# A change to a kernel

A Trainium2 kernel in Tile for eight cores. Each change is traced through the code before it is run; then its result is given, and at the end why.

## The inputs

From the reference program:

~~~python
D_MODEL = 1024
BATCH = 1
SEQ = 512
DEPTH = 2
GRID_W = 64
ROPE_THETA = 10000.0
Q_BLOCK = 128
CHUNK = 128
LN_EPS = 1e-5
A_HEADS = 4
A_QK_DIM = 32
A_V_DIM = 64
A_WIDTH = A_HEADS * A_V_DIM
B_HEADS = 8
B_KV_HEADS = 2
B_HEAD_DIM = 64
B_GROUP = B_HEADS // B_KV_HEADS
B_WIDTH = B_HEADS * B_HEAD_DIM
C_GROUPS = 4
C_GROUP_DIM = 64
C_WIDTH = C_GROUPS * C_GROUP_DIM
MIX_WIDTH = A_WIDTH + B_WIDTH + C_WIDTH
A_QK_COLS = A_HEADS * 2 * A_QK_DIM
B_KV_COLS = B_KV_HEADS * B_HEAD_DIM
IN_SPLITS = (A_QK_COLS, A_QK_COLS, A_WIDTH, B_WIDTH, B_KV_COLS, B_KV_COLS, C_WIDTH, C_WIDTH)
IN_COLS = sum(IN_SPLITS)
IN_OFFSETS = tuple(int(o) for o in np.cumsum(IN_SPLITS)[:-1])
FFN_HIDDEN = -(-8 * D_MODEL // (3 * 256)) * 256
DEEPNORM_ALPHA = (2 * DEPTH) ** 0.25
DEEPNORM_BETA = (8 * DEPTH) ** -0.25
kernel_name = 'hymba_style_diffattn_gqa_axial_gmlp_deepnorm_encoder'
_drawn_inputs = setup_float32
def setup_float32(seed: int = 0) -> dict:
    key = jax.random.key(0)
    ks = jax.random.split(key, 20)
    nrm = jax.random.normal
    f32 = jnp.float32
    def gain(k, shape):
        return 1.0 + 0.02 * nrm(k, shape, f32)
    def bias(k, shape):
        return 0.02 * nrm(k, shape, f32)
    return {
        'x': nrm(ks[0], (BATCH, SEQ, D_MODEL), f32),
        'w_in': nrm(ks[1], (DEPTH, D_MODEL, IN_COLS), f32) * D_MODEL ** -0.5,
        'w_out': nrm(ks[2], (DEPTH, MIX_WIDTH, D_MODEL), f32) * (MIX_WIDTH ** -0.5 * DEEPNORM_BETA),
        'lam_qk': 0.1 * nrm(ks[3], (DEPTH, 4, A_QK_DIM), f32),
        'a_subln_g': gain(ks[4], (DEPTH, A_V_DIM)),
        'b_q_norm_g': gain(ks[5], (DEPTH, B_HEAD_DIM)),
        'b_k_norm_g': gain(ks[6], (DEPTH, B_HEAD_DIM)),
        'c_ln_g': gain(ks[7], (DEPTH, C_WIDTH)),
        'c_ln_b': bias(ks[8], (DEPTH, C_WIDTH)),
        'c_w_s': nrm(ks[9], (DEPTH, C_GROUPS, CHUNK, CHUNK), f32) * CHUNK ** -0.5,
        'c_b_s': gain(ks[10], (DEPTH, C_GROUPS, CHUNK)),
        'ln1_g': gain(ks[11], (DEPTH, D_MODEL)),
        'ln1_b': bias(ks[12], (DEPTH, D_MODEL)),
        'w_gate': nrm(ks[13], (DEPTH, D_MODEL, FFN_HIDDEN), f32) * D_MODEL ** -0.5,
        'w_up': nrm(ks[14], (DEPTH, D_MODEL, FFN_HIDDEN), f32) * D_MODEL ** -0.5,
        'w_down': nrm(ks[15], (DEPTH, FFN_HIDDEN, D_MODEL), f32) * (FFN_HIDDEN ** -0.5 * DEEPNORM_BETA),
        'ln2_g': gain(ks[16], (DEPTH, D_MODEL)),
        'ln2_b': bias(ks[17], (DEPTH, D_MODEL)),
    }
def setup_float32(seed=0):
    import zlib
    import numpy as np
    out = dict(_drawn_inputs(seed))
    spreads = {}
    factors = {'lam_qk': 4.083,
     'a_subln_g': 8.0,
     'b_q_norm_g': 8.0,
     'b_k_norm_g': 8.0,
     'c_ln_g': 8.0,
     'c_ln_b': 8.0,
     'c_b_s': 8.0}
    for name, (base, spread) in spreads.items():
        noise = np.random.default_rng([zlib.crc32(name.encode()), seed]).standard_normal(out[name].shape)
        drawn = base * np.exp(spread * noise) if base else spread * noise
        out[name] = __import__('jax').numpy.asarray(drawn.astype(out[name].dtype))
    for name, factor in factors.items():
        out[name] = (out[name] * factor).astype(out[name].dtype)
    return out
def setup_inputs():
    return {k: jnp.asarray(v).astype(jnp.bfloat16) for k, v in setup_float32(0).items()}
~~~

## The kernel

This version passes the check below. Parts that the changes do not touch are left out, as marked.

~~~python
import math
import numpy as np
import concourse.bass as bass
import concourse.tile as tile
from concourse import mybir
BF = mybir.dt.bfloat16
F32 = mybir.dt.float32
ACT = mybir.ActivationFunctionType
ALU = mybir.AluOpType
AX = mybir.AxisListType
GROUPS = [list(range(8))]
ALL8 = ("core_a", "core_b", "hbm")
# ... lines 13 to 53 left out
def kernel(tc, ins, outs):
# ... lines 55 to 57 left out
    ins = {k: v[:] for k, v in ins.items()}
# ... lines 59 to 61 left out
    with ExitStack() as st:
        P = st.enter_context(tc.sbuf_pool(name="per", bufs=1))
        W = st.enter_context(tc.sbuf_pool(name="wrk", bufs=1))
        PS = st.enter_context(tc.psum_pool(name="ps", bufs=1))
        def bank(b, name, shape, dt=F32):
            return PS.tile(shape, dt, name=name, tag="bank%d" % b)
        SYNC = mybir.DependencyInfo(mybir.DependencyClass.Sync, mybir.DependencyReason.DATA)
        queue = []
        def load(dst, src, after=None, depth=2):
            i = nc.sync.dma_start(out=dst, in_=src)
            if after is not None:
                tc.add_manual_dep(i.ins, after.ins.name, SYNC, reason="load window")
            if len(queue) >= depth:
                tc.add_manual_dep(i.ins, queue[-depth].ins.name, SYNC, reason="load depth")
# ... lines 76 to 80 left out
        xr = P.tile([64, 1024], BF, name="xr")
        nc.sync.dma_start(out=xr[:], in_=ins["x"][0])
        mats = P.tile([128, 6, 128], BF, name="mats")
        nc.scalar.dma_start(out=mats[:], in_=mat_d[:])
        tab = P.tile([128, 257], F32, name="tab")
        nc.scalar.dma_start(out=tab[:], in_=tab_d[bass.ds(nc.scalar.partition_id(), 1), :, :].rearrange("o p f -> (o p) f"))
        wi, wo, wg, wu, wd = [], [], [], [], []
        for l in range(2):
            wi.append(P.tile([128, 8, 2048], BF, name="wi%d" % l, tag="wi"))
            wo.append(P.tile([128, 8, 1024], BF, name="wo%d" % l, tag="wo"))
# ... lines 91 to 97 stand in the diff
        wsr = P.tile([64, 2, 4, 128], BF, name="wsr")
        kall = P.tile([65, 6, 8, 64], BF, name="kall")
        vall = P.tile([128, 4, 384], BF, name="vall")
        call = P.tile([128, 4, 256], BF, name="call")
        qA = P.tile([65, 4, 2, 64], BF, name="qA")
        qB = P.tile([65, 8, 64], BF, name="qB")
        def load_in(l, c0, c1, after=None, depth=2):
            s_ = ins["w_in"][l].rearrange("(k p) c -> p k c", p=128)
            load(wi[l][:, :, c0:c1], s_[:, :, c0:c1], after, depth)
        def load_wout(l, after=None):
            for h in range(4):
                load(wo[l][:, 2 * h:2 * h + 2, :], ins["w_out"][l, 256 * h:256 * h + 256].rearrange("(k p) c -> p k c", p=128), after)
                after = None
        def load_gu(l, after=None):
            for h in range(2):
                for (w, nm) in ((wg, "w_gate"), (wu, "w_up")):
                    load(w[l][:, 4 * h:4 * h + 4, :],
                         ins[nm][l, 512 * h:512 * h + 512].rearrange("(k p) c -> p k c", p=128), after)
                    after = None
        def load_down(l):
            load(wd[l][:, 0:2, :], ins["w_down"][l, 0:256].rearrange("(k p) c -> p k c", p=128))
            load(wd[l][0:96, 2, :], ins["w_down"][l, 256:352])
# ... lines 120 to 124 left out
        nc.sync.dma_start(out=wsr[:], in_=ins["c_w_s"].rearrange("l g p q -> p l g q"))
        load_in(0, 512, 768, depth=3)
        nc.sync.dma_start(out=cgb[:, 0], in_=ins["c_ln_g"].unsqueeze(0).broadcast_to([64, 2, 256]))
        nc.sync.dma_start(out=cgb[:, 1], in_=ins["c_ln_b"].unsqueeze(0).broadcast_to([64, 2, 256]))
        bsv = ins["c_b_s"].rearrange("l (j h) p -> h l j p", h=2)
        for h in range(2):
            nc.sync.dma_start(out=bsr[64 * h:64 * h + 64], in_=bsv[h].unsqueeze(0).broadcast_to([64, 2, 2, 64]))
        load_in(0, 1792, 2048, depth=3)
        load_in(0, 1536, 1792)
# ... lines 134 to 143 stand in the diff
        nc.gpsimd.memset(qA[:], 0.0)
        nc.gpsimd.memset(kall[64:65], 1.0)
        ident, alphaI, bones, perm = mats[:, 0, :], mats[:, 1, :], mats[:, 2, :], mats[:, 5, :]
        ones = P.tile([128, 64], BF, name="ones")
        nc.vector.memset(ones[:], 1.0)
        onesm = P.tile([128, 128], BF, name="onesm")
        nc.vector.memset(onesm[:], 1.0 / 1024)
        epsc = P.tile([128, 1], F32, name="epsc")
        nc.vector.memset(epsc[:], EPS)
        pxt = bank(0, "pxt", [128, 8, 64], BF)
        for k in range(8):
            nc.tensor.transpose(pxt[:, k, :], xr[:, 128 * k:128 * k + 128], ident[0:64, 0:64])
        xT = P.tile([128, 8, 64], BF, name="xT_in")
        nc.vector.tensor_copy(xT[:], pxt[:])
        xlo = None
        lp = P.tile([128, 2, 2, 32], F32, name="lp")
        lamv = lamr[:].rearrange("p l (a b) d -> p l a b d", b=2)
        for l in range(2):
            nc.gpsimd.tensor_mul(lp[:, l], lamv[:, l, :, 0, :], lamv[:, l, :, 1, :])
        tb = tab[:, 0:256].rearrange("p (w t) -> p w t", w=4)
        CK, SK, CQ, SQ, gA, nlam = [], [], [], [], [], []
        for l in range(2):
            CK.append(P.tile([128, 3, 64], F32, name="ck%d" % l))
# ... lines 167 to 189 stand in the diff
                                     bg[:, pi, 2 + l:3 + l].unsqueeze(2).broadcast_to([128, 4, 64]))
        tables(0)
        def setup_rest():
            tables(1)
            ls = P.tile([128, 2, 2], F32, name="ls")
            nc.vector.reduce_sum(ls[:], lp[:], axis=AX.X)
            le = P.tile([128, 2, 2], F32, name="le")
            nc.scalar.activation(le[:], ls[:], ACT.Exp)
            for l in range(2):
                lam_init = 0.8 - 0.6 * math.exp(-0.3 * l)
                ga = P.tile([128, 1], F32, name="ga%d" % l)
                nc.vector.tensor_scalar_mul(ga[:], bg[:, 0, l:l + 1], 1.0 - lam_init)
                gA.append(ga)
                nl = P.tile([128, 1], F32, name="nl%d" % l)
                nc.vector.tensor_sub(nl[:], le[:, l, 1:2], le[:, l, 0:1])
                nc.vector.tensor_scalar_add(nl[:], nl[:], -lam_init)
# ... lines 206 to 213 stand in the diff
        def spatial_weights(l, b):
            pw = bank(b, "pw%d" % l, [128, 4, 4, 64], BF)
            for g in range(4):
                for a_ in range(4):
                    nc.tensor.transpose(pw[:, a_, g, :], wrep[:, l, g, a_, :], ident[0:64, 0:64])
            nc.scalar.activation(wsm[l][:], pw[:], ACT.Copy, scale=tab[:, 256:257])
        def rstd(dst, src, scale, parts):
            nc.scalar.activation(dst, src, ACT.Ln, bias=epsc[parts], scale=scale)
            nc.scalar.activation(dst, dst, ACT.Exp, scale=-0.5)
# ... lines 223 to 248 stand in the diff
        def remainder(z, xh, g0, b0, eng):
            xf = W.tile([128, 8, 64], F32, name="xf")
            for k in range(8):
                eng.tensor_scalar(xf[:, k, :], z[:, k, :], vecT[:, g0 + k:g0 + k + 1],
                                  vecT[:, b0 + k:b0 + k + 1], ALU.mult, ALU.add)
            xl = W.tile([128, 8, 64], BF, name="xl", bufs=2)
            eng.tensor_sub(xl[:], xf[:], xh[:])
# ... lines 256 to 266 stand in the diff
                nc.gpsimd.tensor_scalar(self.sq[:], self.sq[:], 0.044715, 1.0, ALU.mult, ALU.add)
                nc.gpsimd.tensor_mul(self.xc[:], self.sq[:], self.xc[:])
            def sigmoid(self):
                nc.scalar.activation(self.e[:], self.xc[:], ACT.Exp, scale=-2.0 * math.sqrt(2.0 / math.pi))
# ... lines 271 to 277 stand in the diff
            last = l == 1
            pk = bank(0, "pk", [128, 3, 64])
            kc = (256, 384, 1280)
            for j in range(3):
                for k in range(8):
                    nc.tensor.matmul(pk[:, j, :], wl[:, k, kc[j]:kc[j] + 128], xT[:, k, :],
                                     start=(k == 0 and j == 0), stop=(k == 7), skip_group_check=True)
            pqa = bank(3, "pqa", [128, 2, 64])
            for j in range(2):
                for k in range(8):
                    nc.tensor.matmul(pqa[:, j, :], wl[:, k, 128 * j:128 * j + 128], xT[:, k, :],
                                     start=(k == 0 and j == 0), stop=(k == 7), skip_group_check=True)
            kb = W.tile([128, 3, 64], BF, name="kb")
            nc.scalar.copy(kb[:], pk[:])
            ksq = W.tile([128, 64], BF, name="ksq")
            nc.scalar.activation(ksq[:], pk[:, 2, :], ACT.Square)
# ... lines 294 to 299 left out
            pqb = bank(5, "pqb", [128, 4, 64])
# ... lines 301 to 316 left out
            for h in range(2):
                s = slice(64 * h, 64 * h + 64)
                nc.vector.tensor_mul(ksend[:, 4 + h, :], t3[s, :], rk[s, :])
            pra = bank(4, "pra", [128, 2, 64])
            nc.tensor.matmul(pra[:], perm, qba[:], start=True, stop=True)
            u1a = W.tile([128, 2, 64], F32, name="u1a")
            nc.vector.tensor_mul(u1a[:], pqa[:], CK[l][:, 0:2, :])
            u2a = W.tile([128, 2, 64], F32, name="u2a")
            nc.vector.tensor_mul(u2a[:], pra[:], SK[l][:, 0:2, :])
            for h in range(2):
                for c in range(2):
                    s = slice(64 * h + 32 * c, 64 * h + 32 * c + 32)
                    nc.vector.tensor_add(qA[32 * c:32 * c + 32, h::2, c, :], u1a[s], u2a[s])
            pv = bank(0, "pv", [64, 384])
            def proj_v():
                for k in range(8):
                    nc.tensor.matmul(pv[:, 0:256], xT[:, k, :], wl[:, k, 512:768],
# ... lines 334 to 344 stand in the diff
            nc.scalar.activation(qsq[:], pqb[:], ACT.Square)
            prb = bank(6, "prb", [128, 4, 64])
# ... lines 347 to 367 stand in the diff
            ug = W.tile([128, 2, 64], F32, name="ug")
            gc = Gelu("gc", pcv[:], [64, 256], cg[:])
            gu_ = Gelu("gu", pu[:], [128, 2, 64], ug[:])
            def proj_cv():
                for k in range(8):
                    nc.tensor.matmul(pcv[:], xT[:, k, :], wl[:, k, 1792:2048], start=(k == 0), stop=(k == 7))
            def proj_u():
                for j in range(2):
                    for k in range(8):
                        nc.tensor.matmul(pu[:, j, :], wl[:, k, 1536 + 128 * j:1664 + 128 * j], xT[:, k, :],
                                         start=(k == 0 and j == 0), stop=(k == 7), skip_group_check=True)
# ... lines 379 to 409 stand in the diff
                    for v in range(4):
                        nc.tensor.matmul(rt[64:65, 128 * v:128 * v + 128], nmx[:, 4 * grp + v:4 * grp + v + 1], ident,
                                         start=True, stop=True)
                    if grp == 0:
                        nc.scalar.copy(qA[64:65], rt[64:65, :])
                    else:
                        nc.vector.tensor_copy(qB[64:65], rt[64:65, :])
# ... lines 417 to 420 left out
                csend = W.tile([64, 256], BF, name="csend")
                def cv_stats():
                    nc.vector.bn_stats(cst[:], cg[:])
                    nc.vector.bn_aggr(cmv[:], cst[:])
                    rstd(crs[:], cmv[:, 1:2], 1.0, slice(0, 64))
                def cv_norm():
                    nc.vector.tensor_scalar(cn[:], cg[:], cmv[:, 0:1], crs[:], ALU.subtract, ALU.mult)
                    nc.gpsimd.tensor_mul(cn[:], cn[:], cgb[:, 0, l, :])
# ... lines 429 to 450 stand in the diff
                    s2 = bank(s2b[grp, kt], "s2", [128, 512])
                    for h in range(nh):
                        rhs = qA[:, h, :, :] if grp == 0 else qB[:, 4 * h:4 * h + 4, :]
                        keys = kall[:, 4 * grp + h, :, :].rearrange("p r t -> p (r t)")[:, kt::4]
                        nc.tensor.matmul(s2[:, w * h:w * h + w], keys, rhs, start=True, stop=True)
                    pe = W.tile([128, 512], BF, name="pe", bufs=6)
                    nc.scalar.activation(pe[:], s2[:], ACT.Exp, scale=SCALE[grp])
                    pes[grp, kt] = pe
                def gather(grp, kt):
                    po, pe = pos[grp], pes[grp, kt]
                    for i in range(2):
                        for par in range(2):
                            o = po[64 * par:64 * par + 64, 128 * i:128 * i + 128]
                            if grp == 0:
                                hc = 64 * (2 * i + par)
                                rhs = pe[:].rearrange("p (h c) -> p h c", h=4)[:, 2 * i + par, :]
                            else:
                                hc = 256 + 64 * i
                                rhs = pe[:].rearrange("p (g a b t) -> p g a b t", g=2, a=2, b=2)[:, i, :, par, :]
                            nc.tensor.matmul(o, vall[:, kt, hc:hc + 64], rhs, start=(kt == 0 and i == 0),
                                             stop=(kt == 3), skip_group_check=True)
                    for par in range(2):
                        if grp == 0:
                            rhs = pe[:].rearrange("p (i b c) -> p i b c", i=2, b=2)[:, :, par, :]
                        else:
# ... lines 476 to 553 stand in the diff
                        for t in range(4):
                            o = 64 * (g % 2)
                            nc.tensor.matmul(pcm[o:o + 64, g // 2, :], call[:, t, 64 * g:64 * g + 64],
# ... lines 557 to 571 stand in the diff
            with tc.collective(replica_groups=GROUPS, shared_outs=[t_[:] for t_ in xa], sems=3) as cc:
                incs = []
                for p, (a, b) in enumerate(PC):
                    for k in range(a, b):
                        nc.vector.scalar_tensor_tensor(xh[:, k, :], yc[:, k, :], vecT[:, g0 + k:g0 + k + 1], rs[:],
                                                       ALU.mult, ALU.mult)
                    incs.append(cc.remote_dma_broadcast_einops(
                        xa[p][:], xh[:, a:b, :].rearrange("p k t -> p (k t)"),
                        remote_sem=cc.sems[p], repeat="R p f -> S p R f"))
                z = W.tile([128, 8, 64], F32, name="z")
                nc.vector.tensor_mul(z[:], yc[:], bc(rs))
                xl = remainder(z, xh, g0, b0, nc.vector)
                ws = (wg[l], wu[l])
                pcb = bank(7, "pcb", [128, 3, 2])
                cb = W.tile([128, 3, 2], F32, name="cb")
                for ht in range(3):
                    n = HID[ht]
                    for gu in range(2):
                        for k in range(8):
                            nc.tensor.matmul(pcb[:n, ht, gu:gu + 1], ws[gu][:, k, 128 * ht:128 * ht + n],
                                             vecTb[:, b0 + k:b0 + k + 1], start=(k == 0), stop=(k == 7))
                nc.vector.tensor_copy(cb[:, 0:2], pcb[:, 0:2])
                nc.vector.tensor_copy(cb[0:96, 2], pcb[0:96, 2])
                pgu = [[bank(2 * ht + gu, "pgu", [128, 512]) for gu in range(2)] for ht in range(3)]
                hid = []
                for p, (a, b) in enumerate(PC):
                    cc.wait_inc(cc.sems[p], incs[p], acquire=[xa[p][:]])
                    for ht in range(3):
                        n = HID[ht]
                        for gu in range(2):
                            for k in range(a, b):
# ... lines 603 to 613 stand in the diff
                nc.scalar.activation(sg[:n, :], pgu[ht][0][:n, :], ACT.Silu, bias=cb[:n, ht, 0:1])
                hd = W.tile([128, 512], BF, name="hd", bufs=3)
                nc.vector.scalar_tensor_tensor(hd[:n, :], pgu[ht][1][:n, :], cb[:n, ht, 1:2], sg[:n, :], ALU.add, ALU.mult)
                hid.append(hd)
            lnexp()
            if not last:
                load_in(1, 256, 512, gate_mm)
                load_in(1, 0, 256)
                load_in(1, 1280, 1536)
                load_in(1, 768, 1024)
                load_in(1, 1024, 1280)
# ... lines 625 to 633 stand in the diff
            def fl(t_):
                return t_[:].rearrange("p s m t -> p s (m t)")
            with tc.collective(replica_groups=GROUPS, shared_outs=[fl(t_) for t_ in rcvb], sems=3) as cc:
# ... lines 637 to 643 stand in the diff
                                             start=(ht == 0), stop=(ht == 2))
                        dst = snd[p][:, :, m - a, :]
                        s_ = pd[:].rearrange("p (s t) -> p s t", s=8)
                        if m == 7:
                            nc.scalar.copy(dst[:, 0:4], s_[:, 0:4])
                            nc.vector.tensor_copy(dst[:, 4:8], s_[:, 4:8])
                        elif m % 2 == 0:
                            nc.scalar.copy(dst, s_)
                        else:
                            nc.vector.tensor_copy(dst, s_)
                    incs.append(cc.remote_dma_broadcast_einops(fl(rcvb[p]), fl(snd[p]), remote_sem=cc.sems[p],
# ... lines 655 to 671 stand in the diff
            if not last:
                xlo = remainder(z, xT, g0, b0, nc.gpsimd)
        fo = P.tile([64, 1024], BF, name="fo")
        fa = [P.tile([64, 8, 512], BF, name="fa%d" % h, tag="wi" if h else "wo") for h in range(2)]
        with tc.collective(replica_groups=GROUPS, shared_outs=[f[:] for f in fa], sems=2) as cc:
            inc = []
            for h in range(2):
                pf = bank(h, "pf", [64, 512], BF)
                for k in range(4):
                    nc.tensor.transpose(pf[:, 128 * k:128 * k + 128], xT[:, 4 * h + k, :], ident)
                (nc.scalar.copy if h == 0 else nc.vector.tensor_copy)(fo[:, 512 * h:512 * h + 512], pf[:])
                inc.append(cc.remote_dma_broadcast_einops(fa[h][:], fo[:, 512 * h:512 * h + 512], remote_sem=cc.sems[h],
                                                          repeat="R p f -> S p R f"))
            for h in range(2):
                cc.wait_inc(cc.sems[h], inc[h], acquire=[fa[h][:]])
# ... lines 687 to 689 left out
~~~

## The check

Each version is built for the chip and then run in the instruction-level simulator with its race detector on. The run must end, and the outputs must be finite and agree with the reference within bounds. A version can fail by a data race, a semaphore race, a deadlock, NaN or inf, wrong values, a read of memory that it has not written, or a refusal by the build. The simulator fills memory that was never written with NaN and refuses most reads of bytes that still belong to an earlier tile. Tile gives a tile its slot at its first write; tiles of one tag take their slots in the order in which the code first writes them, while other ready work may be reordered; a deadlock over slots is found when the kernel is built.

## Change 1, to the kernel above

~~~diff
--- before.py
+++ after.py
@@ -91,7 +91,10 @@
             wg.append(P.tile([128, 8, 352], BF, name="wg%d" % l))
             wu.append(P.tile([128, 8, 352], BF, name="wu%d" % l))
             wd.append(P.tile([128, 3, 1024], BF, name="wd%d" % l))
-        vec = P.tile([72, 128], BF, name="vec")
+        vec = P.tile([64, 128], BF, name="vec")
+        vecs = P.tile([6, 64], BF, name="vecs")
+        for i, nm in enumerate(("a_subln_g", "b_q_norm_g", "b_k_norm_g")):
+            nc.scalar.dma_start(out=vecs[2 * i:2 * i + 2, :], in_=ins[nm])
         lamr = P.tile([128, 2, 4, 32], BF, name="lamr")
         cgb = P.tile([64, 2, 2, 256], BF, name="cgb")
         bsr = P.tile([128, 2, 2, 64], BF, name="bsr")
@@ -134,10 +137,7 @@
         load_wout(0)
         load_gu(0)
         load_down(0)
-        nc.gpsimd.memset(vec[64:72, :], 0.0)
         lnexp()
-        for i, nm in enumerate(("a_subln_g", "b_q_norm_g", "b_k_norm_g")):
-            nc.scalar.dma_start(out=vec[64 + 2 * i:66 + 2 * i, 0:64], in_=ins[nm])
         for i, nm in enumerate(("ln1_g", "ln1_b", "ln2_g", "ln2_b")):
             nc.scalar.dma_start(out=vec[16 * i:16 * i + 16, :], in_=ins[nm].rearrange("l (k p) -> (l k) p", p=128))
         nc.gpsimd.dma_start(out=lamr[:], in_=ins["lam_qk"].unsqueeze(0).broadcast_to([128, 2, 4, 32]))
@@ -167,23 +167,25 @@
             SK.append(P.tile([128, 3, 64], F32, name="sk%d" % l))
             CQ.append(P.tile([128, 4, 64], F32, name="cq%d" % l))
             SQ.append(P.tile([128, 4, 64], F32, name="sq%d" % l))
-        for l in range(2):
-            for (dst, w) in ((CK, 0), (SK, 1)):
-                for j in range(2):
-                    nc.gpsimd.tensor_copy(dst[l][:, j, :], tb[:, w, :])
-        pvt = bank(1, "pvt", [128, 72], BF)
-        nc.tensor.transpose(pvt[:], vec[:], ident[0:72, 0:72])
-        vecT = P.tile([128, 72], F32, name="vecT")
-        nc.vector.tensor_copy(vecT[:], pvt[:])
-        vecTb = P.tile([128, 72], BF, name="vecTb")
-        nc.vector.tensor_copy(vecTb[:], pvt[:])
+        pvt = bank(1, "pvt", [64, 6], BF)
+        nc.tensor.transpose(pvt[:], vecs[:], ident[0:6, 0:6])
+        vsT = P.tile([64, 6], BF, name="vsT")
+        nc.vector.tensor_copy(vsT[:], pvt[:])
         pg = bank(2, "pg", [128, 2, 6])
-        nc.tensor.matmul(pg[:, 0, :], mats[0:64, 3, :], vecTb[0:64, 64:70], start=True, stop=True)
-        nc.tensor.matmul(pg[:, 1, :], mats[0:64, 4, :], vecTb[0:64, 64:70], start=True, stop=True)
+        nc.tensor.matmul(pg[:, 0, :], mats[0:64, 3, :], vsT[:], start=True, stop=True)
+        nc.tensor.matmul(pg[:, 1, :], mats[0:64, 4, :], vsT[:], start=True, stop=True)
         bg = P.tile([128, 2, 6], F32, name="bg")
         nc.vector.tensor_copy(bg[:], pg[:])
+        vecT = P.tile([128, 64], F32, name="vecT")
+        vecTb = P.tile([128, 64], BF, name="vecTb")
+        def ln_vectors():
+            pvl = bank(3, "pvl", [128, 64], BF)
+            nc.tensor.transpose(pvl[:], vec[:], ident[0:64, 0:64])
+            nc.vector.tensor_copy(vecT[:], pvl[:])
+            nc.vector.tensor_copy(vecTb[:], pvl[:])
         def tables(l):
             for (dst, w, pi) in ((CK, 0, 0), (SK, 1, 1)):
+                nc.vector.tensor_copy(dst[l][:, 0:2, :], tb[:, w, :].unsqueeze(1).broadcast_to([128, 2, 64]))
                 nc.vector.tensor_scalar_mul(dst[l][:, 2, :], tb[:, 2 + w, :], bg[:, pi, 4 + l:5 + l])
             for (dst, w, pi) in ((CQ, 0, 0), (SQ, 1, 1)):
                 nc.vector.tensor_mul(dst[l][:], tb[:, 2 + w, :].unsqueeze(1).broadcast_to([128, 4, 64]),
@@ -206,8 +208,8 @@
                 nlam.append(nl)
         wrep = P.tile([64, 2, 4, 4, 128], BF, name="wrep")
         wsm = [P.tile([128, 4, 4, 64], BF, name="wm%d" % l) for l in range(2)]
-        def rep_ws():
-            for l in range(2):
+        def rep_ws(l):
+            if True:
                 for t in range(4):
                     nc.gpsimd.tensor_copy(wrep[:, l, :, :, 32 * t:32 * t + 32],
                                           wsr[:, l].rearrange("p g (q a) -> p g a q", a=4))
@@ -223,26 +225,28 @@
         def ln_stats(y, bst):
             ysq = W.tile([128, 8, 64], BF, name="ysq")
             yb = W.tile([128, 8, 64], BF, name="yb")
-            nc.scalar.activation(ysq[:], y[:], ACT.Square)
-            for h in range(2):
-                nc.vector.tensor_copy(yb[:, 4 * h:4 * h + 4], y[:, 4 * h:4 * h + 4])
-            pst = bank(bst, "pst", [128, 2, 64])
-            for k in range(4):
-                nc.tensor.matmul(pst[:, 0, :], onesm[:], yb[:, k, :], start=(k == 0), stop=False)
-            for k in range(4, 8):
-                nc.tensor.matmul(pst[:, 0, :], onesm[:], yb[:, k, :], start=False, stop=(k == 7))
-            for k in range(8):
-                nc.tensor.matmul(pst[:, 1, :], onesm[:], ysq[:, k, :], start=(k == 0), stop=(k == 7))
+            h0, h1 = slice(0, 4), slice(4, 8)
+            nc.scalar.activation(ysq[:, h0], y[0][:], ACT.Square)
+            nc.scalar.activation(ysq[:, h1], y[1][:], ACT.Square)
+            nc.vector.tensor_copy(yb[:, h1], y[1][:])
+            nc.vector.tensor_copy(yb[:, h0], y[0][:])
+            pst = [bank(b_, "pst", [128, 64]) for b_ in bst]
+            for (w, src, ks) in ((1, ysq, range(4)), (0, yb, range(4, 8)), (1, ysq, range(4, 8)), (0, yb, range(4))):
+                for k in ks:
+                    first_, last_ = (4, 3) if w == 0 else (0, 7)
+                    nc.tensor.matmul(pst[w][:], onesm[:], src[:, k, :], start=(k == first_), stop=(k == last_))
             mean = W.tile([128, 64], F32, name="mean")
-            nc.vector.tensor_copy(mean[:], pst[:, 0, :])
             msq = W.tile([128, 64], F32, name="msq")
-            nc.vector.tensor_mul(msq[:], mean[:], mean[:])
+            nc.scalar.activation(msq[:], pst[0][:], ACT.Square)
+            nc.vector.tensor_copy(mean[:], pst[0][:])
             var = W.tile([128, 64], F32, name="var")
-            nc.vector.tensor_sub(var[:], pst[:, 1, :], msq[:])
+            nc.vector.tensor_sub(var[:], pst[1][:], msq[:])
             rs = W.tile([128, 64], F32, name="rs")
             rstd(rs[:], var[:], 1.0, slice(0, 128))
             yc = W.tile([128, 8, 64], F32, name="yc")
-            nc.vector.tensor_sub(yc[:], y[:], mean[:].unsqueeze(1).broadcast_to([128, 8, 64]))
+            mb = mean[:].unsqueeze(1).broadcast_to([128, 4, 64])
+            for h in range(2):
+                nc.vector.tensor_sub(yc[:, 4 * h:4 * h + 4], y[h][:], mb)
             return yc, rs
         def bc(t):
             return t[:].unsqueeze(1).broadcast_to([128, 8, 64])
@@ -256,11 +260,12 @@
             return xl
         class Gelu:
             def __init__(self, nm, x, shape, out):
-                self.x, self.out = x, out
-                for t in ("xc", "sq", "e"):
+                self.ps, self.out = x, out
+                for t in ("x", "xc", "sq", "e"):
                     setattr(self, t, W.tile(shape, F32, name=nm + t))
             def clamp(self):
-                nc.vector.tensor_scalar(self.xc[:], self.x, 10.0, -10.0, ALU.min, ALU.max)
+                nc.scalar.copy(self.x[:], self.ps)
+                nc.gpsimd.tensor_scalar(self.xc[:], self.x[:], 10.0, -10.0, ALU.min, ALU.max)
             def square(self):
                 nc.scalar.activation(self.sq[:], self.xc[:], ACT.Square)
             def cubic(self):
@@ -271,7 +276,7 @@
                 nc.scalar.activation(self.e[:], self.e[:], ACT.Ln, bias=1.0)
                 nc.scalar.activation(self.e[:], self.e[:], ACT.Exp, scale=-1.0)
             def finish(self, eng):
-                eng.tensor_mul(self.out, self.x, self.e[:])
+                eng.tensor_mul(self.out, self.x[:], self.e[:])
         SCALE = (32 ** -0.5, 0.125)
         for l in range(2):
             wl = wi[l]
@@ -334,11 +339,6 @@
                                      start=(k == 0), stop=(k == 7), skip_group_check=True)
                     nc.tensor.matmul(pv[:, 256:384], xT[:, k, :], wl[:, k, 1408:1536],
                                      start=False, stop=(k == 7), skip_group_check=True)
-            if last:
-                proj_v()
-            else:
-                setup_rest()
-                rep_ws()
             qbb = W.tile([128, 4, 64], BF, name="qbb")
             nc.scalar.copy(qbb[:], pqb[:])
             qsq = W.tile([128, 4, 64], BF, name="qsq")
@@ -347,21 +347,21 @@
             nc.tensor.matmul(prb[:], perm, qbb[:], start=True, stop=True)
             pqs = bank(2, "pqs", [128, 4, 64])
             nc.tensor.matmul(pqs[:], bones, qsq[:], start=True, stop=True)
-            if not last:
-                proj_v()
+            proj_v()
             rq = W.tile([128, 4, 64], F32, name="rq")
             rstd(rq[:], pqs[:], 1.0 / 64, slice(0, 128))
             vsend = W.tile([64, 384], BF, name="vsend")
             nc.scalar.copy(vsend[:], pv[:])
             u1b = W.tile([128, 4, 64], F32, name="u1b")
-            nc.vector.tensor_mul(u1b[:], pqb[:], CQ[l][:])
             u2b = W.tile([128, 4, 64], F32, name="u2b")
-            nc.vector.tensor_mul(u2b[:], prb[:], SQ[l][:])
-            u3b = W.tile([128, 4, 64], F32, name="u3b")
-            nc.vector.tensor_add(u3b[:], u1b[:], u2b[:])
-            for h in range(2):
-                s = slice(64 * h, 64 * h + 64)
-                nc.vector.tensor_mul(qB[0:64, h::2, :], u3b[s], rq[s])
+            def q_rope(eng):
+                nc.vector.tensor_mul(u1b[:], pqb[:], CQ[l][:])
+                nc.vector.tensor_mul(u2b[:], prb[:], SQ[l][:])
+                eng.tensor_add(u1b[:], u1b[:], u2b[:])
+            def q_norm(eng):
+                for h in range(2):
+                    s = slice(64 * h, 64 * h + 64)
+                    eng.tensor_mul(qB[0:64, h::2, :], u1b[s], rq[s])
             pcv = bank(1, "pcv", [64, 256])
             pu = bank(7, "pu", [128, 2, 64])
             cg = W.tile([64, 256], F32, name="cg")
@@ -379,31 +379,34 @@
             with tc.collective(replica_groups=GROUPS, shared_outs=[kall[0:64], vall[:], call[:]], sems=3) as cc:
                 s0, s1, s2_ = cc.sems
                 i0 = cc.remote_dma_broadcast_einops(kall[0:64], ksend[:], remote_sem=s0, repeat="R p h t -> S p h R t")
+                if last:
+                    q_rope(nc.gpsimd)
+                else:
+                    q_rope(nc.vector)
+                    q_norm(nc.vector)
+                    rep_ws(0)
                 i1 = cc.remote_dma_broadcast_einops(vall[:], vsend[:], remote_sem=s1,
                                                     repeat="R (p a) c -> S (R p) a c", sizes={"a": 4})
-                cc.wait_inc(s0, i0, acquire=[kall[0:64]])
                 if last:
+                    q_norm(nc.gpsimd)
                     proj_cv()
                     proj_u()
                     gc.clamp()
-                    gc.square()
                     gu_.clamp()
-                    gu_.square()
-                    gc.cubic()
-                    gu_.cubic()
-                    gc.sigmoid()
-                    gu_.sigmoid()
-                    gc.finish(nc.vector)
-                    gu_.finish(nc.vector)
+                cc.wait_inc(s0, i0, acquire=[kall[0:64]])
                 nmx = W.tile([128, 8], BF, name="nmx")
                 sb = (3, 4, 0, 2, 5, 6, 3, 4)
                 def first(u):
                     s1p = bank(sb[u], "s1p", [128, 512])
                     if u < 4:
-                        nc.tensor.matmul(s1p[:], qA[0:64, u, :, :], kall[0:64, u, :, :], start=True, stop=True)
+                        mm = nc.tensor.matmul(s1p[:], qA[0:64, u, :, :], kall[0:64, u, :, :], start=True, stop=True)
                     else:
                         nc.tensor.matmul(s1p[:], qB[0:64, 2 * (u - 4):2 * (u - 4) + 2, :],
                                          kall[0:64, 4 + (u - 4) // 2, :, :], start=True, stop=True)
+                    if last and u == 0:
+                        load_wout(1, mm)
+                        load_gu(1)
+                        load_down(1)
                     nc.vector.tensor_reduce(nmx[:, u:u + 1], s1p[:], axis=AX.X, op=ALU.max, negate=True)
                 def rows(grp, b):
                     rt = bank(b, "rt", [128, 512])
@@ -429,22 +432,18 @@
                     nc.gpsimd.tensor_add(csend[:], cn[:], cgb[:, 1, l, :])
                 for u in range(4):
                     first(u)
-                if last:
-                    cv_stats()
+                if not last:
+                    spatial_weights(0, 7)
                 for u in range(4, 8):
                     first(u)
-                    if u == 5 and last:
-                        cv_norm()
                 if not last:
                     proj_cv()
                     gc.clamp()
-                    gc.square()
-                    gc.cubic()
-                rows(0, 1 if last else 2)
+                rows(0, 2)
                 mixT = W.tile([128, 8, 64], BF, name="mixT")
                 pos = [None, None]
                 pes = {}
-                s2b = {(0, 0): 0, (0, 1): 2, (0, 2): 5, (0, 3): 6, (1, 0): 0, (1, 1): 2, (1, 2): 5, (1, 3): 6}
+                s2b = {(0, 0): 0, (0, 1): 2, (0, 2): 5, (0, 3): 0, (1, 0): 2, (1, 1): 5, (1, 2): 0, (1, 3): 2}
                 def score(grp, kt):
                     nh = 4 if grp == 0 else 2
                     w = 512 // nh
@@ -476,78 +475,76 @@
                             rhs = pe[:].rearrange("p (i b t) -> p i b t", i=4, b=2)[:, :, par, :]
                         nc.tensor.matmul(po[64 * par:64 * par + 64, 256:512], ones[:], rhs, start=False,
                                          stop=(kt == 3), skip_group_check=True)
+                if not last:
+                    setup_rest()
                 rcs = [W.tile([128, 256], F32, name="rc%d" % g) for g in range(2)]
                 def recip(grp):
                     nc.scalar.activation(rcs[grp][:], pos[grp][:, 256:512], ACT.Ln)
                     nc.scalar.activation(rcs[grp][:], rcs[grp][:], ACT.Exp, scale=-1.0)
                 score(0, 0)
+                gc.square()
+                gc.cubic()
                 score(0, 1)
-                if last:
-                    pos[0] = bank(7, "po", [128, 512])
-                    cc.wait_inc(s1, i1, acquire=[vall[:]])
-                else:
+                if not last:
                     proj_u()
                     gu_.clamp()
-                    gu_.square()
-                    gu_.cubic()
-                    pos[0] = bank(3, "po", [128, 512])
-                    cc.wait_inc(s1, i1, acquire=[vall[:]])
                 score(0, 2)
+                gu_.square()
+                gu_.cubic()
+                score(0, 3)
+                cc.wait_inc(s1, i1, acquire=[vall[:]])
+                pos[0] = bank(3, "po", [128, 512])
+                rows(1, 4)
                 gather(0, 0)
-                score(0, 3)
+                gc.sigmoid()
+                score(1, 0)
                 gather(0, 1)
-                rows(1, 4)
-                if not last:
-                    gc.sigmoid()
-                    gc.finish(nc.vector)
-                    cv_stats()
-                    cv_norm()
-                i2 = cc.remote_dma_broadcast_einops(call[:], csend[:], remote_sem=s2_,
-                                                    repeat="R (p a) c -> S (R p) a c", sizes={"a": 4})
-                score(1, 0)
                 gather(0, 2)
                 gather(0, 3)
                 score(1, 1)
+                gc.finish(nc.gpsimd)
+                gu_.sigmoid()
+                gu_.finish(nc.gpsimd)
                 recip(0)
+                score(1, 2)
+                cv_stats()
                 on = W.tile([128, 2, 2, 64], F32, name="on")
                 onf = on[:].rearrange("p a b c -> p (a b c)")
                 nc.vector.tensor_mul(onf, pos[0][:, 0:256], rcs[0][:])
+                cv_norm()
+                i2 = cc.remote_dma_broadcast_einops(call[:], csend[:], remote_sem=s2_,
+                                                    repeat="R (p a) c -> S (R p) a c", sizes={"a": 4})
                 ao = W.tile([128, 2, 64], F32, name="ao")
                 nc.vector.scalar_tensor_tensor(ao[:], on[:, :, 1, :], nlam[l][:], on[:, :, 0, :], ALU.mult, ALU.add)
                 asq = W.tile([128, 2, 64], BF, name="asq")
                 nc.vector.tensor_mul(asq[:], ao[:], ao[:])
-                if not last:
-                    gu_.sigmoid()
-                    gu_.finish(nc.vector)
-                pos[1] = bank(3 if last else 7, "po", [128, 512])
-                score(1, 2)
+                pos[1] = bank(7, "po", [128, 512])
                 gather(1, 0)
                 score(1, 3)
                 gather(1, 1)
-                pas = bank(1, "pas", [128, 2, 64])
+                gather(1, 2)
+                pas = bank(4, "pas", [128, 2, 64])
                 nc.tensor.matmul(pas[:], bones, asq[:], start=True, stop=True)
-                gather(1, 2)
+                y1 = [bank(6, "y1a", [128, 4, 64]), bank(1, "y1b", [128, 4, 64])]
+                for h in range(2):
+                    nc.tensor.matmul(y1[h][:], alphaI, xT[:, 4 * h:4 * h + 4], start=True, stop=False, skip_group_check=True)
+                    if xlo is not None:
+                        nc.tensor.matmul(y1[h][:], alphaI, xlo[:, 4 * h:4 * h + 4], start=False, stop=False,
+                                         skip_group_check=True)
                 gather(1, 3)
                 ar = W.tile([128, 2, 64], F32, name="ar")
+                rstd(ar[:], pas[:], 1.0 / 64, slice(0, 128))
+                nc.vector.scalar_tensor_tensor(mixT[:, 0:2, :], ao[:], gA[l][:], ar[:], ALU.mult, ALU.mult)
                 recip(1)
-                rstd(ar[:], pas[:], 1.0 / 64, slice(0, 128))
                 nc.vector.tensor_mul(mixT[:, 2:6, :], pos[1][:, 0:256].rearrange("p (a b) -> p a b", b=64),
                                      rcs[1][:].rearrange("p (a b) -> p a b", b=64))
-                nc.vector.scalar_tensor_tensor(mixT[:, 0:2, :], ao[:], gA[l][:], ar[:], ALU.mult, ALU.mult)
-                if not last:
-                    spatial_weights(0, 0)
-                    spatial_weights(1, 2)
-                y1 = bank(6, "y1", [128, 8, 64])
-                nc.tensor.matmul(y1[:], alphaI, xT[:], start=True, stop=False, skip_group_check=True)
-                if xlo is not None:
-                    nc.tensor.matmul(y1[:], alphaI, xlo[:], start=False, stop=False, skip_group_check=True)
                 cc.wait_inc(s2_, i2, acquire=[call[:]])
                 def out_proj(ks, done):
-                    for k in ks:
-                        for m in range(8):
-                            nc.tensor.matmul(y1[:, m, :], wo[l][:, k, 128 * m:128 * m + 128], mixT[:, k, :],
+                    for m in range(8):
+                        for k in ks:
+                            nc.tensor.matmul(y1[m // 4][:, m % 4, :], wo[l][:, k, 128 * m:128 * m + 128], mixT[:, k, :],
                                              start=False, stop=(k == done), skip_group_check=True)
-                pcm = bank(4, "pcm", [128, 2, 64])
+                pcm = bank(5, "pcm", [128, 2, 64])
                 cm = W.tile([128, 2, 64], F32, name="cm")
                 def spatial():
                     for g in range(4):
@@ -557,15 +554,18 @@
                                              wsm[l][:, t, g, :], start=(t == 0), stop=(t == 3))
                     nc.vector.tensor_add(cm[:], pcm[:], bsr[:, l])
                     nc.vector.tensor_mul(mixT[:, 6:8, :], cm[:], ug[:])
+                out_proj((0, 1), None)
                 if last:
                     spatial()
-                    out_proj((2, 3, 4, 5, 0, 1, 6, 7), 7)
+                    out_proj((6, 7, 2, 3, 4, 5), 5)
                 else:
-                    out_proj((2, 3, 4, 5, 0, 1), None)
+                    out_proj((2, 3, 4, 5), None)
                     spatial()
                     out_proj((6, 7), 7)
+            if not last:
+                ln_vectors()
             g0, b0 = 8 * l, 16 + 8 * l
-            yc, rs = ln_stats(y1, 0)
+            yc, rs = ln_stats(y1, (0, 2))
             xh = W.tile([128, 8, 64], BF, name="xh", bufs=2)
             PC = ((0, 2), (2, 5), (5, 8))
             xa = [W.tile([128, 8, 64 * (b - a)], BF, name="xa%d" % p) for p, (a, b) in enumerate(PC)]
@@ -603,11 +603,15 @@
                                 mm = nc.tensor.matmul(pgu[ht][gu][:n, :], ws[gu][:, k, 128 * ht:128 * ht + n],
                                                       xa[p][:, :, 64 * (k - a):64 * (k - a) + 64],
                                                       start=(k == 0), stop=(k == 7))
-                                if l == 0 and p == 2 and k == a and ht == 0 and gu == 0:
+                                if l == 0 and p == 0 and k == a and ht == 0 and gu == 0:
                                     gate_mm = mm
-            y2 = bank(6, "y2", [128, 8, 64])
-            nc.tensor.matmul(y2[:], alphaI, xh[:], start=True, stop=False, skip_group_check=True)
-            nc.tensor.matmul(y2[:], alphaI, xl[:], start=False, stop=False, skip_group_check=True)
+            y2 = [bank(6, "y2a", [128, 4, 64]), bank(7, "y2b", [128, 4, 64])]
+            for h in range(2):
+                for j, t_ in enumerate((xh, xl)):
+                    nc.tensor.matmul(y2[h][:], alphaI, t_[:, 4 * h:4 * h + 4], start=(j == 0), stop=False,
+                                     skip_group_check=True)
+            if not last:
+                rep_ws(1)
             for ht in range(3):
                 n = HID[ht]
                 sg = W.tile([128, 512], F32, name="sg", bufs=2)
@@ -625,9 +629,6 @@
                 load_in(1, 512, 768)
                 load_in(1, 1792, 2048)
                 load_in(1, 1536, 1792)
-                load_wout(1)
-                load_gu(1)
-                load_down(1)
             MC = ((0, 3), (3, 6), (6, 8))
             snd = [W.tile([128, 8, b - a, 64], BF, name="snd%d" % p) for p, (a, b) in enumerate(MC)]
             rcvb = [W.tile([128, 8, b - a, 64], BF, name="rcv%d" % p) for p, (a, b) in enumerate(MC)]
@@ -637,7 +638,7 @@
                 incs = []
                 for p, (a, b) in enumerate(MC):
                     for m in range(a, b):
-                        pd = bank((7, 0, 1, 2, 3, 4, 5, 7)[m], "pd", [128, 512])
+                        pd = bank((0, 1, 2, 3, 4, 5, 0, 1)[m], "pd", [128, 512])
                         for ht in range(3):
                             n = HID[ht]
                             nc.tensor.matmul(pd[:], wd[l][:n, ht, 128 * m:128 * m + 128], hid[ht][:n, :],
@@ -655,17 +656,24 @@
                                                                rearrange="R p S f -> S p R f"))
                 for p, (a, b) in enumerate(MC):
                     cc.wait_inc(cc.sems[p], incs[p], acquire=[fl(rcvb[p])])
-                    for r in range(8):
-                        nc.tensor.matmul(y2[:, a:b, :], ident, rcvb[p][:, r, :, :],
-                                         start=False, stop=(r == 7), skip_group_check=True)
+                    for lo, hi in ((a, min(b, 4)), (max(a, 4), b)):
+                        if lo >= hi:
+                            continue
+                        for r in range(8):
+                            nc.tensor.matmul(y2[lo // 4][:, lo % 4:lo % 4 + hi - lo, :], ident, rcvb[p][:, r, lo - a:hi - a, :],
+                                             start=False, stop=(r == 7), skip_group_check=True)
+                if not last:
+                    spatial_weights(1, 2)
             g0, b0 = 32 + 8 * l, 48 + 8 * l
-            yc, rs = ln_stats(y2, 4)
+            yc, rs = ln_stats(y2, (4, 5))
             z = W.tile([128, 8, 64], F32, name="z")
-            nc.vector.tensor_mul(z[:], yc[:], bc(rs))
+            rb = rs[:].unsqueeze(1).broadcast_to([128, 4, 64])
+            nc.vector.tensor_mul(z[:, 0:4], yc[:, 0:4], rb)
+            nc.gpsimd.tensor_mul(z[:, 4:8], yc[:, 4:8], rb)
             xT = W.tile([128, 8, 64], BF, name="xh", bufs=2)
             for k in range(8):
                 gk, bk = vecT[:, g0 + k:g0 + k + 1], vecT[:, b0 + k:b0 + k + 1]
-                if k % 2 == 0:
+                if k not in (3, 6, 7):
                     nc.vector.tensor_scalar(xT[:, k, :], z[:, k, :], gk, bk, ALU.mult, ALU.add)
                 else:
                     nc.scalar.activation(xT[:, k, :], z[:, k, :], ACT.Identity, bias=bk, scale=gk)
~~~

### Trace

1. The hunks in order.
 - `vec` shrinks to `[64,128]`; new `vecs` `[6,64]` is filled by three scalar-queue DMAs.
 - The memset of rows 64 to 72 and the old DMAs go.
 - `pvt` (bank 1), `vsT`, `pg` (bank 2); `ln_vectors` (bank 3) now writes `vecT`/`vecTb`; `tables` fills `CK`/`SK` planes 0:2.
 - `rep_ws(l)` is per layer.
 - `ln_stats` takes two y halves and two pst banks.
 - `Gelu` gains an SBUF tile `x`.
 - `proj_v`, `setup_rest` and `rep_ws` move; `q_rope`/`q_norm` take an engine; `u3b` goes.
 - Collective 1: sends, waits, loads of layer 1 weights, s2 banks, gathers, `pas`(4), `y1`(6,1), `pcm`(5).
 - `gate_mm` moves to p=0; y2 becomes banks 6,7; pd banks change; reduction is split; `spatial_weights(1, 2)` moves; z is split.

2. Vectors. `vecs[2 * i:2 * i + 2, :]` for i=0,1,2 covers rows 0..5. The transpose gives `[64,6]`: an even run of bf16. `pg` uses K=64 with rhs `vsT` `[64,6]`. Columns are a_subln 0,1, q 2,3, k 4,5, matching `bg[:, 0, l:l + 1]`, `2 + l` and `4 + l`. Four DMAs of 16 rows fill all 64 rows of `vec`, so the lost memset leaves no hole.

3. Is `vecT` read before `ln_vectors`? It runs in layer 0 after collective 1 and before `ln_stats(y1, (0, 2))`. The printed reads are `scalar_tensor_tensor(xh...)`, `remainder`, `pcb` and the xT loop, all later in code. `ident[0:64, 0:64]` suits 64 rows. Bank 3 last held `pos[0]`, whose readers are `recip(0)` and the `onf` multiply, both earlier.

4. CK/SK. `dst[l][:, 0:2, :]` takes `tb[:, w, :]` broadcast to `[128,2,64]`, and plane 2 the scaled table. Layer 0 is written by `tables(0)`; layer 1 by `setup_rest`, now before `score(0, 0)` of layer 0. `nlam[0]` and `gA[0]` are first indexed after that call, so the Python lists are filled.

5. wrep and wsm. `rep_ws(0)` sits after `q_norm`; `spatial_weights(0, 7)` follows `first(3)`. `pw` is 4*4*64*2 = 2048 B, one bank. Bank 7 next takes `pu` (after `score(0,1)`), so pw comes first in code and its sole reader, the activation into `wsm[0]`, precedes. `rep_ws(1)` comes before `spatial_weights(1, 2)` at the end of layer 0's down collective; bank 2 held pd m=2, already copied to `snd`.

6. Attention banks, in code order.
 - Bank 0: pk, pv, s1p u=2, s2(0,0), s2(0,3), s2(1,2), pst. `proj_v()` follows pk's printed readers `kb` and `ksq`; lines 294-316 are left out. vsend reads pv before u=2.
 - Bank 2, in the printed lines: pqs, u=3, rt group 0, s2(0,1), s2(1,0), s2(1,3), pst.
 - Bank 5: pqb, u=4, s2(0,2), s2(1,1), pcm. pqb's last reader is `q_rope`, before u=4.
 - Bank 6: prb, u=5, y1a. Bank 4: pra, u=1, u=7, rt group 1, pas. Bank 3: pqa, u=0, u=6, po.
 - Bank 1, in the printed lines: pcv, y1b; bank 7: pw in layer 0 (step 5), pu, po. `Gelu.finish` now multiplies `self.x[:]`, the SBUF copy, so pcv and pu die at `clamp`, well before y1b and `pos[1]`.
 No tile is read after its successor's first write in code, so no slot cycle forms here.

7. Can `pe` with bufs=6 lock? Writes run (0,0)..(0,3),(1,0),(1,1), six slots. The seventh, `score(1, 2)`, needs (0,0), read last in `gather(0, 0)`, already issued. The eighth needs (0,1), also gathered. In layer 1 the slots continue from gathered tiles.

8. Score inputs. `rows(0, 2)` writes qA row 64 after all eight `first` calls. `rows(1, 4)` writes qB row 64 before `score(1, 0)`. `vall` is acquired before `gather(0, 0)`.

9. GELU in both layers. Layer 0: gc clamp after `proj_cv`, square and cubic after score(0,0); gu clamp after `proj_u`, then square. Layer 1: both clamps precede the s0 wait, and the shared later code does the rest. GpSimd touches only `x`, `xc`, `sq`, `e`, all SBUF; ScalarE evacuates PSUM. `gc.finish` precedes `cv_stats`, then `cv_norm` writes `csend` before i2.

10. GpSimd `q_norm` in layer 1: `u1b[64:128]` and `rq[64:128]` write `qB[0:64, 1::2, :]`. Is a partition shift legal there? The Trainium skill says each GpSimd core works its native 16 partitions for tensor_tensor, but does not say that differing input and output starts are refused. Starts are 64 and 0, quadrant aligned, both inputs alike. The risk stays open but small. The add before it on the same engine is a read-after-write through `u1b`; Tile generates the needed wait.

11. Collective waits. Each core sends i0 and i1 before its s0 wait. i2 follows the s1 wait, but every s1 arrival needs only peers' i1, which depends on no s1 wait, so there is no cross-core circle. Each of s0, s1, s2_ still has one send and one wait.

12. Weights. `load_wout(1, mm)` fires at u=0 in layer 1, where `mm` was just bound. wo[1] needs wo[0]'s reads, all in layer 0. Reads of wo[1], wg[1], wu[1] and wd[1] come later in code and are tracked. `gate_mm` at p=0, k=0 is bound in layer 0 before `load_in(1, 256, 512, gate_mm)`, and wi[0]'s readers are past.

13. Output accumulation. Each y1 half starts with one full `[128,256]` alphaI matmul, so no later start clears its bank. Layer 1 ends with k=5, order (6,7,2,3,4,5); layer 0 ends with k=7. All eight k appear once in each, and `mixT[:, 0:2]` is written before `out_proj((0, 1), None)`.

14. `ln_stats`. Mean starts at k=4 and stops at k=3 over yb; squares start at 0 and stop at 7 over ysq. Separate banks mean neither start disturbs the other. `var` has one PSUM input.

15. FFN. pgu uses 0..5; y1b in bank 1 is last read by `yc`, before pgu. y2b in bank 7 follows pcb, read into `cb`. pd m=6,7 reuse 0,1 after the copies of m=0,1. Reduction pieces: (0,3); (3,4) and (4,6); (6,8). For p=1 the offsets are 0:1 into column 3 and 1:3 into columns 0:2 of y2b. All eight m are covered. pst in 4,5 follows pd m=4,5.

16. z halves come from VectorE and GpSimd in SBUF; k = 3, 6, 7 go to ScalarE, the rest to VectorE. Full coverage. Space: `gcx` 1 KiB and `gux` 512 B are offset by the removed 1 KiB `u3b`.

17. No fault was followed to a failure. The riskiest new access is the GpSimd `q_norm` with shifted partitions; the bank reuse of pcv and pu is closed by `nc.scalar.copy(self.x[:], self.ps)`. The forecast is a pass.

Verdict before the run: it passes the check (chance of passing: 80 in 100).

### Result

The version passed the check.

## Why change 1 passed

A near version deadlocked:

~~~text
concourse.bass_interp.DeadlockException: Deadlock detected!
Tile pvl_722 (needed by I-723, InstMatmult from kernel.py::183) is waiting for a slot of tag 'bank1' of pool 'ps' (bufs=1); all of that tag's slots are held by y1b_621.
If the tiles on a line above must be live at the same time, raise bufs= for their tag or give some of them another tag.
Core 0, ins I-724, InstTensorCopy from kernel.py::184 deadlocked waiting for instruction I-723, InstMatmult from kernel.py::183 to complete in instruction I-724
Core 0, ins I-725, InstTensorCopy from kernel.py::185 deadlocked waiting for instruction I-724, InstTensorCopy from kernel.py::184 to start in instruction I-725
[cut]
~~~

From that version to this one:

~~~diff
--- before.py
+++ after.py
@@ -180,5 +180,5 @@
         vecTb = P.tile([128, 64], BF, name="vecTb")
         def ln_vectors():
-            pvl = bank(1, "pvl", [128, 64], BF)
+            pvl = bank(3, "pvl", [128, 64], BF)
             nc.tensor.transpose(pvl[:], vec[:], ident[0:64, 0:64])
             nc.vector.tensor_copy(vecT[:], pvl[:])
~~~

The easiest place to break was the slot of `pvl`. `ln_vectors()` runs in layer 0 between `out_proj((6, 7), 7)` and `ln_stats(y1, (0, 2))`. At that point `y1b`, in bank 1, still has readers to come in code order: the Square, the `yb` copy and the `yc` subtraction inside `ln_stats`.

The line that keeps it right is `pvl = bank(3, "pvl", [128, 64], BF)`. The latest printed tile of tag bank3 before it is `pos[0]`, a `po`, whose readers are `recip(0)` and the `onf` multiply. Both come earlier, so the slot comes free.

The near version differs only in `bank(1, ...)`. Its message says `pvl_722` waits for a slot of `bank1`, all held by `y1b_621`. The cycle, likely: `y1b` is released only after the `yc` subtraction; that subtraction stands in VectorE's queue behind the `vecT` and `vecTb` copies I-724 and I-725, which wait for the transpose I-723, which waits for `y1b`'s slot. The two copies share VectorE with the `yb` copy and the `yc` subtraction; the Square of `y1b` is on ScalarE. The part of the message that would show the last link is cut.

A safe rule follows from the message and the statement of the check: with `bufs=1`, a tile's first write should not precede, in code, the last read of the previous tile of its tag.

The trace in hindsight. The forecast was right. Step 3 decided it: it placed `ln_vectors` before `ln_stats(y1, (0, 2))` and named bank 3's last reads, "`recip(0)` and the `onf` multiply, both earlier". Step 6 lists `pcv` and `y1b` for bank 1 and the attention tiles of bank 3, but its bank-3 list omits `pvl`, which step 3 covers; it did not remark that `y1b` is live across that call.

Step 11 gives the code's order correctly, but it argues from a wrong ground: "Each core sends i0 and i1 before its s0 wait" and "i2 follows the s1 wait" are used as if `cc.wait_inc` were something that executes. By default it executes nothing; later accesses to the acquired buffer wait. The conclusion stands.

The open doubt of step 10, GpSimd `q_norm` from partitions 64 to 0, is settled for the checker only; on a chip it is not run. Step 6 rested in part on left-out lines for `pk`. Step 9 is false in "GpSimd touches only `x`, `xc`, `sq`, `e`": `finish(nc.gpsimd)` also writes `self.out`, which is `cg` or `ug`; both are in SBUF, so its conclusion stands. Step 16 is false in "offset": `gcx` and `gux` add 1.5 KiB per partition and `u3b` gives back 1 KiB, so these three leave 512 B more in use.

To carry over. When a helper with its own PSUM tile is moved between the writes and the last reads of another tile, check that its tag, at `bufs=1`, is not the one that still-live tile holds.
